# A change to a kernel

A Trainium2 kernel in raw Bass. Each change is traced through the code before it is run; then its result is given, and at the end why.

## The inputs

From the reference program:

~~~python
D_MODEL = 1024
BATCH = 1
SEQ = 512
DEPTH = 1
HEAD_DIM = 64
A_HEADS = 8
A_KV_HEADS = 2
A_WINDOW = 128
B_HEADS = 8
B_KV_GROUPS = 2
CMP_BLOCK = 32
CMP_STRIDE = 16
CMP_HIDDEN = 256
SLC_BLOCK = 64
SLC_TOPK = 16
NSA_WINDOW = 512
NUM_BUCKETS = 32
MAX_DISTANCE = 128
D_FF = 2816
CONV_WIDTH = 3
Q_BLOCK = 128
EPS = 1e-6
NEG = -1e30
BIG = 1e30
A_Q_DIM = A_HEADS * HEAD_DIM
A_KV_DIM = A_KV_HEADS * HEAD_DIM
B_Q_DIM = B_HEADS * HEAD_DIM
B_KV_DIM = B_KV_GROUPS * HEAD_DIM
B_GATE_DIM = 3 * B_HEADS
IN_SPLITS = (A_Q_DIM, A_KV_DIM, A_KV_DIM, B_Q_DIM, B_KV_DIM, B_KV_DIM, B_KV_DIM, B_KV_DIM, B_KV_DIM, B_KV_DIM, B_GATE_DIM, D_MODEL, D_MODEL)
IN_DIM = sum(IN_SPLITS)
IN_OFFSETS = tuple(int(o) for o in np.cumsum(IN_SPLITS)[:-1])
MEM_TOKENS = 256
ROPE_THETA = 10000.0
RMS_EPS = 1e-6
NEG_INF = -1e30
MLA_HEADS = 8
Q_LORA = 256
KV_LORA = 128
MLA_NOPE = 64
MLA_ROPE = 32
MLA_QK = MLA_NOPE + MLA_ROPE
MLA_V = 64
MLA_W = MLA_HEADS * MLA_V
DIFF_HEADS = 4
DIFF_D = 32
def setup_inputs(seed=0):
    out = dict(first_inputs(seed))
    for name, value in second_inputs(seed + 1).items():
        if name != "x":
            out[name + "_2"] = value
    return out
def setup_inputs(seed=0):
    import zlib
    import numpy as np
    out = dict(_drawn_inputs(seed))
    spreads = {}
    factors = {'norm_mix': 8.0,
     'attn_sinks': 8.0,
     'cmp_pos_k': 8.0,
     'norm_ffn': 3.42,
     'conv_b': 6.588,
     'norm_g_2': 8.0,
     'mla_q_norm_g_2': 8.0,
     'mla_kv_norm_g_2': 8.0,
     'mla_qn_g_2': 8.0,
     'mla_kn_g_2': 8.0,
     'diff_qn_g_2': 8.0,
     'diff_kn_g_2': 8.0,
     'diff_lambda_2': 3.683,
     'diff_subln_g_2': 8.0,
     'mem_norm_g_2': 8.0,
     'mem_qn_g_2': 8.0,
     'mem_kn_g_2': 8.0}
    for name, (base, spread) in spreads.items():
        noise = np.random.default_rng([zlib.crc32(name.encode()), seed]).standard_normal(out[name].shape)
        drawn = base * np.exp(spread * noise) if base else spread * noise
        out[name] = __import__('jax').numpy.asarray(drawn.astype(out[name].dtype))
    for name, factor in factors.items():
        out[name] = (out[name] * factor).astype(out[name].dtype)
    return out
~~~

## The kernel

This version passes the check below. Parts that the changes do not touch are left out, as marked.

~~~python
import math
import numpy as np
import concourse.bass as bass
from concourse import mybir
F = mybir.dt.float32
R = mybir.dt.float32r
I32 = mybir.dt.int32
ALU = mybir.AluOpType
ACT = mybir.ActivationFunctionType
AX = mybir.AxisListType
P = 128
SEQ = 512
# ... lines 13 to 15 left out
DH = 64
# ... lines 17 to 32 left out
GC = AHEAD + [u for i in range(-1, 7) for u in fills(i)]
# ... lines 34 to 51 left out
COL = {}
# ... lines 53 to 65 left out
class Chain:
    def __init__(self, eng, sem):
        self.eng, self.sem, self.n = eng, sem, 0
    def link(self, ins):
        self.n += 1
        ins.then_inc(self.sem, 1)
        self.eng.wait_ge(self.sem, self.n)
def build(nc, t, out):
    from contextlib import ExitStack
    ctx = ExitStack()
    with ctx:
        def sb(name, shape, dt=F):
            return ctx.enter_context(nc.sbuf_tensor(name, shape, dt))
        def sem(name):
            return ctx.enter_context(nc.semaphore(name))
        X = sb("X", [P, KT, SEQ])
        FX = sb("FX", [P, 8, SEQ])
# ... lines 83 to 94 left out
        CL = sb("CL", [P, NCOL])
# ... lines 96 to 107 left out
        PS = ctx.enter_context(nc.psum_tensor("PS", [P, 8, SEQ], F))
        tb_dram = nc.dram_tensor("bias_rows", [16, OH], F, kind="Internal").ap()
        bias_a = nc.dram_tensor("bias_a", [NH, P, 256], F, kind="Internal").ap()
        bias_b = nc.dram_tensor("bias_b", [NH, P, SEQ], F, kind="Internal").ap()
        bias_c = nc.dram_tensor("bias_c", [NH, P, CMP_W], F, kind="Internal").ap()
# ... lines 113 to 115 left out
        RT = sb("RT", [P, 10])
# ... lines 117 to 119 left out
        def hi(tile):
            return BHI[:, tile, :] if tile < 24 else HHI[:, tile - 24, :]
        def lo(tile):
            return BLO[:, tile, :] if tile < 24 else HLO[:, tile - 24, :]
        def part(w, tile):
            return (hi, lo)[w](tile)
# ... lines 126 to 133 left out
        ld_x = [sem(f"ld_x{j}") for j in range(4)]
        ld_cols, ld_small, ld_mem, ld_bias = sem("ld_cols"), sem("ld_small"), sem("ld_mem"), [sem("ld_bias0"), sem("ld_bias1")]
        ld_oh, ld_tbl, ld_cmp, st_rows, ld_w2 = sem("ld_oh"), sem("ld_tbl"), sem("ld_cmp"), sem("st_rows"), sem("ld_w2")
        raw_loaded = [sem("raw_loaded0"), sem("raw_loaded1")]
        split_hi, split_lo, unit_used = sem("split_hi"), sem("split_lo"), sem("unit_used")
        consts, dve_step, act_step = sem("consts"), sem("dve_step"), sem("act_step")
        n_sq, n_acc, n_tot, n_rin, n_rstd, n_hi, n_lo, scaled = [sem("norm_" + s) for s in
            ("sq", "acc", "tot", "rin", "rstd", "hi", "lo", "scaled")]
        SCALED = dict(proj=0, merge=11, ffn=19, z=19 + 2 * NF)
        ga_done, ga_sig, ua_half, ua_done, ld_xr = [sem(s) for s in ("ga_done", "ga_sig", "ua_half", "ua_done", "ld_xr")]
        spread, mem_sq = sem("spread"), sem("mem_sq")
        mem_hi, mem_lo = sem("mem_hi"), sem("mem_lo")
        mla_sq = sem("mla_sq")
        oh_mm, oh_ev, tbl_ready = sem("oh_mm"), sem("oh_ev"), sem("tbl_ready")
# ... lines 148 to 153 stand in the diff
            ("gelu_done", "gelu_t", "gelu_copied", "cmp_mm", "cmp_hi", "cmp_lo")]
        merge_act, merge_dve = sem("merge_act"), sem("merge_dve")
        x1_done, x2_done = sem("x1_done"), sem("x2_done")
        ffn_act, ffn_dve = sem("ffn_act"), sem("ffn_dve")
        h_tok, h_sq, h_v, h_rin, h_rs, h_nrm, h_tr, h_hi, h_lo = [sem("head_" + s) for s in
            ("tok", "sq", "v", "rin", "rs", "nrm", "tr", "hi", "lo")]
        z_done, lam_sum, lam_exp, vm_hi, vm_lo = [sem(s) for s in ("z_done", "lam_sum", "lam_exp", "vm_hi", "vm_lo")]
        y_out, stored = sem("y_out"), sem("stored")
        diag = sem("diag")
        ATT = {g: {s: sem(f"{g}_{s}") for s in
                   ("scores", "biased", "exped", "normed", "turned", "p_hi", "p_lo", "pv", "y_f", "y_hi", "y_lo")}
               for g in ("ab", "dm", "mla")}
        dm_sq, dm_tot, dm_rin, dm_rstd, dm_y, dm_hi, dm_lo, k_mm = [sem(s) for s in
            ("dm_sq", "dm_tot", "dm_rin", "dm_rstd", "dm_y", "dm_hi", "dm_lo", "k_mm")]
        DM_ORDER = [("mem", 0), ("diff", 0), ("diff", 1), ("mem", 1), ("diff", 2), ("diff", 3), ("mem", 2), ("mem", 3)]
        CAUSAL = dict(spans=[(0, 128), (0, 256), (0, 384), (0, 512)], place=[(0, 0), (2, 0), (0, 128), (1, 0)],
                      groups=[[1], [0, 2], [3]])
        WITH_CMP = dict(spans=CAUSAL["spans"] + [(0, 32)] * 4,
                        place=CAUSAL["place"] + [(2, 256 + 32 * q_) for q_ in range(4)], groups=[[1, 4, 5, 6, 7], [0, 2], [3]])
        WINDOW = dict(spans=[(0, 128), (0, 256), (128, 256), (256, 256)],
                      place=[(0, 0), (0, 128), (1, 0), (1, 256)], groups=[[0, 1], [2, 3]])
        MEMORY = dict(spans=[(0, 256)] * 4, place=[(0, 0), (0, 256), (1, 0), (1, 256)], groups=[[0, 1], [2, 3]])
# ... lines 176 to 181 stand in the diff
                return GROUP[name][1][m["n"] % 2]
            return PT_AB[m["i"] % 2] if m["i"] else 18
        def causal_kb(kb):
            return kb * P, SEQ
        def window_kb(kb):
            return kb * P, min(SEQ, kb * P + 2 * P)
        def vtok(w, b):
            v = cat(w, V_AT, 3).rearrange("p (t n) -> p t n", t=NT)
            return lambda kb: v[:, kb, b * P:(b + 1) * P]
        ab = []
# ... lines 192 to 209 stand in the diff
        for h in range(4):
            for m in range(2):
                f = 64 * (h % 2) + 32 * m
                rows = slice(f, f + 32)
                dv = [cat(w, DV, 2).rearrange("p (t n) -> p t n", t=NT) for w in (0, 1)]
                dm.append(dict(kind="bias", h=h, q=[part(w, DQ + h // 2)[rows] for w in (0, 1)],
                               k=[part(w, DK + h // 2)[rows] for w in (0, 1)],
                               v=[(lambda kb, w=w, h=h, dv=dv: dv[w][:, kb, (h // 2) * P:(h // 2 + 1) * P]) for w in (0, 1)],
                               nkb=4, kb=causal_kb, b0=[384 - 128 * q_ for q_ in range(4)], scale=32 ** -0.5,
                               y=h, rows=slice(64 * (h % 2), 64 * (h % 2) + 64), ytile=Y_DM + h // 2, ztile=4 + h // 2,
                               bank=6 + h % 2, first=m == 1, last=m == 1, mode=("hold", "sub")[m], diff=True, **CAUSAL))
        for h in range(4):
            rows = slice(64 * (h % 2), 64 * (h % 2) + 64)
            mk = [cat(w, MK, 1).rearrange("p (t n) -> p t n", t=2) for w in (0, 1)]
            mv = [cat(w, MV, 1).rearrange("p (t n) -> p t n", t=2) for w in (0, 1)]
            dm.append(dict(kind="bias", b0=[0, 0, 0, 0], h=h, q=[part(w, MQ + h // 2)[rows] for w in (0, 1)],
                           k=[mk[w][rows, h // 2, :] for w in (0, 1)],
                           v=[(lambda kb, w=w, h=h, mv=mv: mv[w][:, kb, (h // 2) * P:(h // 2 + 1) * P]) for w in (0, 1)],
                           nkb=2, kb=lambda kb: (0, SEQ), scale=64 ** -0.5, y=4 + h, rows=rows,
                           ytile=Y_DM + 2 + h // 2, ztile=6 + h // 2, bank=6 + h % 2, first=True, last=True, **MEMORY))
        dm = [m for n, h in DM_ORDER for m in (dm[2 * h:2 * h + 2] if n == "diff" else dm[8 + h:9 + h])]
        for n, m in enumerate([m for m in dm if m["last"]]):
            m["y"], m["bank"] = n, 6 + n % 2
        mla = []
        for h in range(NH):
            lv = [cat(w, LV, 4).rearrange("p (t n) -> p t n", t=NT) for w in (0, 1)]
            mla.append(dict(kind="bias", q=[part(w, LQ + h)[0:96] for w in (0, 1)],
                            k=[part(w, LK[h])[0:96] for w in (0, 1)],
                            v=[(lambda kb, w=w, h=h, lv=lv: lv[w][:, kb, (h // 2) * P:(h // 2 + 1) * P]) for w in (0, 1)],
                            nkb=4, kb=causal_kb, b0=[384 - 128 * q_ for q_ in range(4)], scale=96 ** -0.5,
                            y=h, rows=slice(64 * (h % 2), 64 * (h % 2) + 64), ytile=LQ + h // 2, ztile=h // 2,
                            bank=6 + h % 2, first=True, last=True, **CAUSAL))
        for maps in (ab, dm, mla):
            n = ng = nt = 0
            s_bank, t_bank = {}, {}
            for i, m in enumerate(maps):
                m["g0"], m["t0"] = ng, nt
                m["s_free"], m["t_free"] = [], []
                for g, qs in enumerate(m["groups"]):
                    b = m["place"][qs[0]][0]
                    m["s_free"].append(s_bank.get(b))
# ... lines 251 to 364 left out
        def _(sp):
            sp.dma_start(RAW[:, 0, :], t["wstream"][0]).then_inc(raw_loaded[0], 16)
            sp.dma_start(TBL[0:NBUCKET, :], t["table"]).then_inc(ld_tbl, 16)
            sp.dma_start(FX[0:NBUCKET + 1, :, :].rearrange("p a b -> p (a b)")[:, 0:OH], t["onehot"]).then_inc(ld_oh, 16)
            sp.dma_start(RAW[:, 1, :], t["wstream"][1]).then_inc(raw_loaded[1], 16)
            sp.dma_start(RW[:, :], bass.AP(t["rows"].tensor, 0, [[0, P], [1, NROW]])).then_inc(ld_small, 16)
            sp.dma_start(POS[:, :], t["pos"]).then_inc(ld_small, 16)
            w = t["wstream"]
            for c in range(2, UNIT["wout"] + 1):
# ... lines 374 to 378 left out
                elif c < UNIT["ua"]:
                    kind, n = GC[c - UNIT["gc"]]
# ... lines 381 to 409 left out
        def _(pool):
# ... lines 411 to 425 left out
            with pool.Fori(1, NU // 2) as i:
                for s in range(2):
                    pool.wait_ge(split_hi, 2 * i + (s + 1))
                    pool.tensor_tensor(WLO[:, s, :], RAW[:, s, :], WHI[:, s, :].bitcast(F), ALU.subtract).then_inc(split_lo, 1)
        @block.scalar
        def _(act):
            chain = Chain(act, act_step)
            def stream(c, n=0, i=0):
# ... lines 434 to 438 left out
                act.activation(WHI[:, c % 2, :], RAW[:, c % 2, :], ACT.Copy).then_inc(split_hi, 1)
            def used(c, n=0, i=0):
                act.wait_ge(unit_used, (c + 1) + n * i)
            def norm_tile(k, i, s, done=None):
# ... lines 443 to 449 left out
                act.activation(tile_at(HHI, i, s), x, ACT.Copy, scale=gain_at(NORM_GAIN[k], i, s)).then_inc(n_hi, 1)
                for m in range(per):
                    act.activation(SQ[(n + m) % 2], x, ACT.Square, scale=gain_at("g_final", i, s) if m else 1.0).then_inc(n_sq, 1)
# ... lines 453 to 462 left out
            for kt in range(KT):
                if kt % 2 == 0:
                    act.wait_ge(ld_x[kt // 2], 16)
                act.activation(HHI[:, kt, :], X[:, kt, :], ACT.Copy, scale=col("g_mix", kt)).then_inc(n_hi, 1)
            stream(1)
            for kt in range(KT):
                if kt == 2:
                    stream(2)
                    act.wait_ge(oh_mm, 1)
                    for b in range(5):
                        a, e = OH * b // 5, OH * (b + 1) // 5
                        ins = act.activation(FX[0:16, :, :].rearrange("p a b -> p (a b)")[:, a:e], PS[0:16, 2 + b, 0:e - a], ACT.Copy)
# ... lines 475 to 479 left out
            act.dma_start(tb_dram, FX[0:16, :, :].rearrange("p a b -> p (a b)")[:, 0:OH]).then_inc(st_rows, 16)
# ... lines 481 to 483 left out
            def bias_spread(h0, off, n, heads=NH):
                return bass.AP(tb_dram.tensor, h0 * OH + off + P - 1, [[OH, heads], [-1, P], [1, n]])
            u = UNIT["proj"]
            for c in range(13):
                if c >= 2:
# ... lines 489 to 495 stand in the diff
                if c in (5, 7):
                    half = (c - 5) // 2 * 4
                    act.dma_start(bias_b[half:half + 4], bias_spread(8 + half, OH_A, SEQ, 4)).then_inc(spread, 16)
                if c in (9, 10):
                    for pg in range(4 * (c - 9), 4 * (c - 9) + 4):
# ... lines 501 to 503 left out
            def bias_load(y):
                h = (y % 8 // 2) + 4 * (y % 2)
                n, src = (256, bias_a) if y < 8 else (SEQ, bias_b)
                act.dma_start(FX[:, 2 + y % 2, 0:n], src[h]).then_inc(ld_bias[y % 2], 16)
            u = UNIT["vtok"]
            act.wait_ge(n_rstd, 1)
            def blocks_high(w):
                act.wait_ge(cb_built, w + 1)
                act.activation(cat(0, CB[w], 4), PB[:, 0:2048], ACT.Copy).then_inc(cb_hi, 1)
# ... lines 513 to 517 left out
            for tk in range(NT):
                act.activation(vh[:, tk, :], PS[:, 4 + tk, 0:384], ACT.Copy, scale=RT[:, tk:tk + 1]).then_inc(v_hi, 1)
            for tk in range(NT):
                ins = act.activation(GATE[:, tk, :], PS[:, 4 + tk, 384:408], ACT.Sigmoid, scale=RT[:, tk:tk + 1])
# ... lines 522 to 535 left out
            def attention(name):
                maps, pts = GROUP[name]
                A = ATT[name]
                for i in range(-1, len(maps) + (3 if name == "dm" else 2)):
# ... lines 540 to 543 left out
                    if 0 <= i - 1 < len(maps) and maps[i - 1].get("mode") != "hold":
# ... lines 545 to 547 left out
                        if name == "ab" and i - 1 == 0:
                            used(gc_unit("cmp", 3))
                        if name == "ab" and i - 1 == 1:
                            act.wait_ge(A["pv"], 1)
                        if name == "ab" and i - 1 == 2:
                            used(gc_unit("cmp", 7))
                        pt = turned_slot(name, m)
                        for g, qs in enumerate(m["groups"]):
                            act.wait_ge(A["turned"], m["t0"] + g + 1)
                            for q in [q for q in qs if q <= 4]:
                                for to, src in turned_aps(m, pt, q, 0):
                                    ins = act.activation(to, src, ACT.Copy)
                            ins.then_inc(A["p_hi"], 1)
                    if name == "ab" and i == LAST_CMP + 2:
                        act.wait_ge(gelu_t, 1)
                        act.activation(FX[:, 7, :], PS[:, 2, :], ACT.Copy).then_inc(gelu_copied, 1)
# ... lines 564 to 572 stand in the diff
                            act.wait_ge(A["biased"], m["g0"] + g + 1)
                            for q in qs:
                                nk = m["spans"][q][1]
                                dst = prob_of(m, q)
                                ins = act.activation(dst, dst, ACT.Exp, bias=stat(m, NMAX)[:, q:q + 1], scale=-1.0,
                                                     accum_out=stat(m, SUM)[:, q:q + 1])
                        if m.get("sink"):
                            ins = act.activation(stat(m, SINK), stat(m, NMAX), ACT.Exp,
                                                 bias=row("sinks", 8)[:, m["h"]:m["h"] + 1])
                        ins.then_inc(A["exped"], 1)
                        if "bias" in m and m["last"] and m["bias"] + 1 < 16 and m["bias"] >= 1:
                            act.wait_ge(A["biased"], m["g0"])
                            bias_load(m["bias"] + 1)
                    if name == "ab":
                        for u in fills(i - 1):
                            stream(gc_unit(*u) + 2)
                    if name == "ab" and i == LAST_CMP + 1:
                        act.activation(FX[:, 6, :], PS[:, 2, :], ACT.Gelu_apprx_tanh).then_inc(gelu_done, 1)
                    if name == "ab" and UA_FILL.get(i - 1, 0) % 2:
                        stream(UNIT["ua"] + UA_FILL[i - 1] // 2 + 2)
                    if name == "ab" and i == 8:
                        for n in range(NH):
                            gate_a(n)
                    if tile is not None:
                        act.wait_ge(dm_y, tile + 1)
                        act.activation(hi(Y_DM + tile), YT, ACT.Copy).then_inc(dm_hi, 1)
                    if 0 <= i - 2 < len(maps) and maps[i - 2]["last"]:
                        m = maps[i - 2]
                        rows, yt = m["rows"], hi(m["ytile"])
                        act.wait_ge(A["pv"], m["n"])
                        if name == "ab":
                            act.activation(yt[rows, :], PS[rows, m["bank"], :], ACT.Copy).then_inc(A["y_hi"], 1)
                        elif m.get("diff"):
                            if m["h"] == 2:
                                act.wait_ge(dm_lo, 1)
                            act.activation(YT[rows, :], PS[rows, m["bank"], :], ACT.Copy).then_inc(A["y_hi"], 1)
# ... lines 609 to 611 left out
                        else:
                            act.wait_ge(A["y_f"], m["yf"])
                            act.activation(yt[rows, :], PS[rows, m["bank"], :], ACT.Copy).then_inc(A["y_hi"], 1)
            attention("ab")
            u = UNIT["merge"]
            for j in range(4):
                s = j % 2
                for e in range(2):
                    act.wait_ge(scaled, SCALED["merge"] + 2 * j + e + 1)
                    act.activation(FX[:, 2 * e + s, :], PS[:, 4 * s + e, :], ACT.Sigmoid).then_inc(merge_act, 1)
# ... lines 622 to 627 left out
                for e in range(2):
                    act.wait_ge(merge_dve, 6 * j + 3 + e)
                    act.activation(hi(14 + 2 * j + e), FX[:, 4 + 2 * e + s, :], ACT.Copy).then_inc(merge_act, 1)
                    act.dma_start(X[:, 2 * j + e, :], t["xT"][:, 2 * j + e, :]).then_inc(ld_xr, 16)
            def memory_high():
                used(UNIT["down"] + 21)
                for kt in range(KT):
                    act.activation(mem_part[0][:, kt, :], memx[:, 256 * kt:256 * kt + 256], ACT.Copy,
                                   scale=col("g_mem", kt)).then_inc(mem_hi, 1)
# ... lines 637 to 648 left out
            def ffn(i):
                for s in range(2):
                    pair = 2 * i + s
                    for e in range(2):
# ... lines 653 to 659 left out
                        act.activation(FX[:, 2 * e + s, :], PS[:, 2 * e + s, :], ACT.Identity,
                                       bias=cv[:, 3:4], scale=cv[:, 2:3]).then_inc(ffn_act, 1)
                    act.wait_ge(ffn_dve, 12 * i + (6 * s + 4))
                    act.activation(FX[:, 4 + s, :], FX[:, 2 + s, :], ACT.Silu).then_inc(ffn_act, 1)
                    act.wait_ge(ffn_dve, 12 * i + (6 * s + 5))
                    dst = hi(s) if isinstance(i, int) else BHI[:, bass.ds(pair, 1), :].rearrange("p a b -> p (a b)")
                    act.activation(dst, FX[:, 6 + s, :], ACT.Copy).then_inc(ffn_act, 1)
# ... lines 667 to 670 left out
            act.dma_start(FX[:, 0:4, :].rearrange("p a b -> p (a b)"), t["memT"]).then_inc(ld_mem, 16)
            stream_and_norm("down", 3, 2, x2_done, 0)
            act.wait_ge(ld_mem, 16)
            act.activation(FX[:, 4:8, :].rearrange("p a b -> p (a b)"), memx, ACT.Square).then_inc(mem_sq, 1)
# ... lines 675 to 677 left out
            def head_evac(k):
# ... lines 679 to 681 left out
                for tk in range(h["nt"]):
                    ins = act.activation(TOK[:, tk * h["n"]:(tk + 1) * h["n"]], PS[:, tk, 0:h["n"]], ACT.Copy,
                                         scale=RT[:, h["rt"] + tk:h["rt"] + tk + 1])
                    ins.then_inc(h_tok, 1)
            def head_square(k):
# ... lines 687 to 690 left out
                if "v" in h:
# ... lines 692 to 694 left out
                    act.activation(v, src, ACT.Copy).then_inc(h_v, 1)
# ... lines 696 to 699 left out
            def head_hi(k):
                h = HEADS[k]
                act.wait_ge(h_tr, k + 1)
                for j, tile in enumerate(h["tiles"]):
# ... lines 704 to 708 left out
                    else:
                        ins = act.activation(hi(tile)[0:w, :], PS[0:w, 4 + j, :], ACT.Copy,
                                             scale=CL[0:w, COL[h["gain_t"]]:COL[h["gain_t"]] + 1] if "gain_t" in h else 1.0)
# ... lines 712 to 735 left out
            act.activation(RSTD, PS[:, 6, :], ACT.Copy).then_inc(n_rstd, 1)
# ... lines 737 to 789 left out
            for z in range(8):
                act.wait_ge(scaled, SCALED["z"] + 1 + ZS.index(f"z{z}"))
                act.activation(FX[:, z, :], FX[:, z, :], ACT.Silu).then_inc(z_done, 1)
# ... lines 793 to 800 left out
            for tk in range(NT):
                act.activation(vh[:, tk, :], PS[:, (3, 4, 5, 2)[tk], :], ACT.Copy).then_inc(vm_hi, 1)
# ... lines 803 to 813 left out
        def _(dve):
            chain = Chain(dve, dve_step)
            link = chain.link
            def norm_tile(k, i, s):
                dve.wait_ge(n_hi, 2 * i + (8 * k + s + 1))
                dve.scalar_tensor_tensor(out=tile_at(HLO, i, s), in0=tile_at(X, i, s), scalar=gain_at(NORM_GAIN[k], i, s),
                                         in1=tile_at(HHI, i, s).bitcast(F), op0=ALU.mult, op1=ALU.subtract).then_inc(n_lo, 1)
# ... lines 821 to 830 left out
            def scale(bank):
                dve.tensor_tensor(PS[:, bank, :], PS[:, bank, :], RSTD, ALU.mult).then_inc(scaled, 1)
# ... lines 833 to 836 left out
            def weight_low(c):
                dve.wait_ge(split_hi, c + 1)
                dve.tensor_tensor(WLO[:, c, :], RAW[:, c, :], WHI[:, c, :].bitcast(F), ALU.subtract).then_inc(split_lo, 1)
            weight_low(0)
            dve.wait_ge(ld_cols, 16)
            for kt in range(KT):
                dve.wait_ge(n_hi, kt + 1)
                dve.scalar_tensor_tensor(out=HLO[:, kt, :], in0=X[:, kt, :], scalar=col("g_mix", kt),
                                         in1=HHI[:, kt, :].bitcast(F), op0=ALU.mult, op1=ALU.subtract).then_inc(n_lo, 1)
# ... lines 846 to 857 left out
            link(dve.tensor_tensor(CL[:, COL["g_2"]:COL["g_2"] + 8], CL[:, COL["g_2"]:COL["g_2"] + 8],
                                   CL[:, COL["g_final"]:COL["g_final"] + 8], ALU.mult))
            dve.wait_ge(n_rstd, 1)
            def low_from_psum(dst_lo, dst_hi, src):
                return dve.tensor_tensor(dst_lo, src, dst_hi.bitcast(F), ALU.subtract)
            for c in range(11):
# ... lines 864 to 870 stand in the diff
                dve.tensor_tensor(FX[:, c - 11, :], PS[:, c % 4, :], RSTD, ALU.mult).then_inc(proj_out, 1)
            dve.memset(MSK[0:31, 0:1], 0.0)
            cb = PB[:, 0:2048].rearrange("p (t g i) -> p t g i", t=16, g=2)
            dve.wait_ge(proj_out, 13)
            link(dve.memset(PB[:, 0:2048], 0.0))
            def blocks(w):
                for g in range(2):
                    rows = slice(64 * g, 64 * g + 64)
                    for par in range(2):
                        src = FX[rows, w, par:par + 1]
                        src = bass.AP(src.tensor, src.offset, [list(src.ap[0]), [2, 16], [16, N_CMP]])
                        pos = CL[rows, COL[("pos_k", "pos_v")[w]] + par:COL[("pos_k", "pos_v")[w]] + 32:2]
# ... lines 883 to 885 left out
            def blocks_low(w):
                dve.wait_ge(cb_hi, w + 1)
                dve.tensor_tensor(cat(1, CB[w], 4), PB[:, 0:2048], cat(0, CB[w], 4).bitcast(F),
                                  ALU.subtract).then_inc(cb_lo, 1)
# ... lines 890 to 897 left out
            for tk in range(NT):
                dve.wait_ge(v_hi, NT + 1)
                dve.scalar_tensor_tensor(out=vl[:, tk, :], in0=PS[:, 4 + tk, 0:384], scalar=RT[:, tk:tk + 1],
                                         in1=vh[:, tk, :].bitcast(F), op0=ALU.mult, op1=ALU.subtract).then_inc(v_lo, 1)
            blocks_low(1)
            dve.wait_ge(cb_built, 2)
            link(dve.memset(FX[:, 0, :], 0.0))
            gate_a(0, gc_unit("ga", 0))
            gate_a(1, gc_unit("ga", 1))
            def biased(A, m):
# ... lines 908 to 917 left out
                for g, qs in enumerate(m["groups"]):
                    dve.wait_ge(A["scores"], m["g0"] + g + 1)
# ... lines 920 to 922 left out
                        ins = dve.tensor_tensor_reduce(prob_of(m, q), PS[:, b, o:o + nk], bias_of(m, q), -m["scale"], init,
                                                       ALU.add, ALU.min, stat(m, NMAX)[:, q:q + 1])
                    ins.then_inc(A["biased"], 1)
            def normed(A, m):
# ... lines 927 to 932 left out
                if "cmp" in m:
                    c4 = stat(m, WT)[:, 4:8]
                    dve.tensor_tensor(c4, c4, GATE[:, :, m["cmp"]], ALU.mult).then_inc(dve_step, 1)
# ... lines 936 to 938 left out
                if "cmp" in m:
# ... lines 940 to 942 left out
                for qs in m["groups"]:
                    for q in qs:
                        if q >= 4:
# ... lines 946 to 948 left out
                            continue
                        ap = prob_of(m, q)
                        w = stat(m, WT)[:, q:q + 1]
                        if m.get("mode") == "sub":
                            o = PB[:, (1 - m["i"] % 2) * 1280:(2 - m["i"] % 2) * 1280][:, m["p"][q]:m["p"][q] + m["spans"][q][1]]
# ... lines 954 to 960 left out
            def attention(name):
                maps, pts = GROUP[name]
                A = ATT[name]
                for i in range(-1, len(maps) + (2 if name == "ab" else 3)):
                    steps = [(biased, i + 1), (normed, i)]
                    for f, j in (steps[::-1] if name == "dm" else steps):
                        if 0 <= j < len(maps):
                            f(A, maps[j])
# ... lines 969 to 976 stand in the diff
                    tile = diff_tile(maps, i - 4)
                    if tile is not None:
                        dve.wait_ge(dm_rstd, tile + 1)
                        link(dve.scalar_tensor_tensor(out=YT, in0=YT, scalar=col("subln"), in1=YSQ,
                                                      op0=ALU.mult, op1=ALU.mult))
                        dve.scalar_tensor_tensor(out=YT, in0=YT, scalar=1.0 - LAM_INIT, in1=FX[:, 4 + tile, :],
                                                 op0=ALU.mult, op1=ALU.mult).then_inc(dm_y, 1)
                    if 0 <= i - 3 < len(maps) and "yf" in maps[i - 3]:
                        m = maps[i - 3]
                        rows = m["rows"]
                        dve.wait_ge(A["y_hi"], m["y"] + 1)
                        low_from_psum(lo(m["ytile"])[rows, :], hi(m["ytile"])[rows, :], PS[rows, m["bank"], :]).then_inc(A["y_lo"], 1)
                    if 0 <= i - 1 < len(maps) and maps[i - 1].get("mode") != "hold":
                        m = maps[i - 1]
                        pt = turned_slot(name, m)
                        for g, qs in enumerate(m["groups"]):
                            dve.wait_ge(A["p_hi"], m["t0"] + g + 1)
                            for q in [q for q in qs if q < 4]:
                                for (to_lo, src), (to_hi, _) in zip(turned_aps(m, pt, q, 1), turned_aps(m, pt, q, 0)):
                                    ins = low_from_psum(to_lo, to_hi, src)
                            ins.then_inc(A["p_lo"], 1)
                    if name == "ab":
# ... lines 999 to 1004 stand in the diff
                            dve.wait_ge(unit_used, UNIT["ua"] + n // 2 + 1)
                        else:
                            dve.wait_ge(ua_half, n // 2 + 1)
                        dve.wait_ge(ga_sig, n + 1)
                        dve.tensor_tensor(X[:, n, :], PS[:, ua_bank(n), :], X[:, n, :], ALU.mult).then_inc(ua_done, 1)
                    if tile is not None:
                        dve.wait_ge(dm_hi, tile + 1)
                        low_from_psum(lo(Y_DM + tile), hi(Y_DM + tile), YT).then_inc(dm_lo, 1)
                    if 0 <= i - 2 < len(maps) and maps[i - 2]["last"]:
                        m = maps[i - 2]
                        rows, yh, yl = m["rows"], hi(m["ytile"]), lo(m["ytile"])
                        ps = PS[rows, m["bank"], :]
                        if name == "ab":
                            dve.wait_ge(A["y_hi"], m["y"] + 1)
                            low_from_psum(yl[rows, :], yh[rows, :], ps).then_inc(A["y_lo"], 1)
                        elif not m.get("diff"):
                            dve.wait_ge(A["pv"], m["n"])
                            dve.tensor_tensor(ps, ps, FX[rows, m["ztile"], :], ALU.mult).then_inc(A["y_f"], 1)
# ... lines 1023 to 1028 left out
            attention("ab")
            def rope_angles():
# ... lines 1031 to 1037 left out
                for n, dst, shift in ((1, COS, 0.25), (2, SIN, 0.0)):
                    turns, r = KR[:, :, 16:32], dst[:, :, 16:32]
                    link(dve.tensor_scalar(turns, ang, 1.0 / (2 * math.pi), shift, ALU.mult, ALU.add))
                    link(dve.tensor_scalar(turns, turns, magic, magic, ALU.add, ALU.subtract))
# ... lines 1042 to 1048 left out
            for j in range(4):
# ... lines 1050 to 1069 left out
                for e in range(2):
                    dve.wait_ge(merge_act, 4 * j + 3 + e)
                    n = 14 + 2 * j + e
                    low_from_psum(lo(n), hi(n), FX[:, 4 + 2 * e + s, :]).then_inc(merge_dve, 1)
            def memory_low():
                for kt in range(KT):
                    dve.wait_ge(mem_hi, kt + 1)
                    dve.scalar_tensor_tensor(out=mem_part[1][:, kt, :], in0=memx[:, 256 * kt:256 * kt + 256],
                                             scalar=col("g_mem", kt), in1=mem_part[0][:, kt, :].bitcast(F),
                                             op0=ALU.mult, op1=ALU.subtract).then_inc(mem_lo, 1)
# ... lines 1080 to 1099 left out
            def ffn(i):
                for s in range(2):
# ... lines 1102 to 1118 left out
                    dve.tensor_tensor(FX[:, 6 + s, :], FX[:, 4 + s, :], FX[:, s, :], ALU.mult).then_inc(ffn_dve, 1)
# ... lines 1120 to 1124 left out
                    low_from_psum(l_, h_, FX[:, 6 + s, :]).then_inc(ffn_dve, 1)
# ... lines 1126 to 1138 left out
            def head_norm(k):
# ... lines 1140 to 1169 left out
                if h["rope"] is not None:
                    o, g, w, f = h["rope"]
                    for tk in range(nt):
# ... lines 1173 to 1175 left out
                        for e in range(2):
                            half = slice(8 * e, 8 * e + 8)
                            dve.tensor_tensor(a[:, half], v[:, half], TURN_C[:, e, tk, None, :].broadcast_to([P, 8, 32]), ALU.mult)
                        for e in range(2):
                            half = slice(8 * e, 8 * e + 8)
# ... lines 1181 to 1262 left out
            def z_scale(z, bank):
                dve.wait_ge(unit_used, UNIT["zq"] + ZQ.index(f"z{z}") + 1)
                dve.tensor_tensor(FX[:, z, :], PS[:, bank, :], RSTD, ALU.mult).then_inc(scaled, 1)
# ... lines 1266 to 1308 left out
            for tk in range(NT):
                dve.wait_ge(vm_hi, tk + 1)
                low_from_psum(vl[:, tk, :], vh[:, tk, :], PS[:, (3, 4, 5, 2)[tk], :]).then_inc(vm_lo, 1)
# ... lines 1312 to 1314 left out
        def _(pe):
# ... lines 1316 to 1343 left out
            for c in range(13):
                if c >= 4:
                    pe.wait_ge(proj_out, c - 3)
# ... lines 1347 to 1380 left out
            def compress(n):
                c, w = gc_unit("cmp", n), n // 4
# ... lines 1383 to 1390 left out
            def gc(kind, n):
                if kind == "ga":
# ... lines 1393 to 1395 left out
            pe.wait_ge(proj_out, 13)
            for kind, n in AHEAD:
                gc(kind, n)
            pe.wait_ge(v_lo, 4)
            pe.wait_ge(v_hi, 5)
            def compressed(step):
                if step == LAST_CMP + 1:
                    pe.wait_ge(gelu_done, 1)
                    for j in range(4):
                        ins = pe.transpose(PS[:, 2, j * P:(j + 1) * P], FX[:, 6, j * P:(j + 1) * P], IDN[:, :])
                    ins.then_inc(gelu_t, 1)
                else:
                    pe.wait_ge(gelu_copied, 1)
                    pe.wait_ge(ld_w2, 16)
                    gt = FX[:, 7, :].rearrange("p (w h n) -> p w h n", w=2, h=2)
                    for c in range(2):
                        pe.matmul(PS[:, 2, 0:P], W2[:, 0, c, :], gt[:, 0, c, :], start=c == 0, stop=c == 1)
                    for g in range(2):
                        for c in range(2):
                            ins = pe.matmul(PS[0:32, 2, P + 64 * g:P + 64 * g + 64], gt[:, 1, c, 64 * g:64 * g + 32],
# ... lines 1416 to 1421 stand in the diff
                        pe.wait_ge(A[name], value)
# ... lines 1423 to 1431 stand in the diff
                pr = prob(m)
                for g, qs in enumerate(m["groups"]):
                    pe.wait_ge(A["normed"], m["t0"] + g + 1)
                    if m["t_free"][g]:
                        pe.wait_ge(A["p_lo"], m["t_free"][g])
                    elif "bias" in m:
                        pe.wait_ge(ga_done, 1 if m.get("sink") else 8)
                    for q in qs:
                        if q >= 4:
                            if q == 4:
                                ins = pe.transpose(PS[:, 5, 256:384], prob_cmp(m), IDN[:, :])
                            continue
                        (b, o), (k0, nk) = m["place"][q], m["spans"][q]
                        for j in range(nk // P):
# ... lines 1446 to 1448 left out
            def values(name, A, m, pts):
# ... lines 1450 to 1462 left out
                if m["first"] and name == "ab" and y > 8:
                    pe.wait_ge(ua_done, y - 8)
                pt = turned_slot(name, m)
                for kb in range(m["nkb"]):
                    q0, q1 = m["kb"](kb)
                    ins = three(PS[:, m["bank"], q0:q1], [m["v"][w](kb) for w in (0, 1)],
                                [turned_block(m, pt, kb, w) for w in (0, 1)],
                                m["first"] and kb == 0, m["last"] and kb == m["nkb"] - 1, skip_group_check=True)
                for q in range(NT if "cmp" in m else 0):
# ... lines 1472 to 1514 left out
            def up_a(A, i):
                if i in UA_FILL:
                    n = UA_FILL[i]
                    c = UNIT["ua"] + n // 2
                    if n == 7:
                        pe.wait_ge(A["biased"], ab[-1]["g1"])
                    else:
                        pe.wait_ge(A["y_lo"], 8 + n)
                    half = 4 * (n % 2)
                    unit_T(c, ua_bank(n), lambda j: (hi(j - half), lo(j - half)),
                           subs=range(half, half + 4)).then_inc(unit_used if n % 2 else ua_half, 1)
# ... lines 1526 to 1530 left out
            for j in range(4):
# ... lines 1532 to 1536 left out
                else:
                    pe.wait_ge(ATT["ab"]["y_lo"], 16)
# ... lines 1539 to 1704 left out
def kernel(**inputs):
# ... lines 1706 to 1720 left out
    qa, ka, va, qb, kc, vc, ksl, vsl, kw, vw, gn, ga, gb = [w[:, off[i]:off[i + 1]] for i in range(13)]
# ... lines 1722 to 1756 left out
    rows = np.concatenate([a["mla_qn_g_2"][0], a["mla_kn_g_2"][0], a["diff_qn_g_2"][0], a["diff_kn_g_2"][0],
# ... lines 1758 to 1774 left out
~~~

## The check

Each version is built for the chip and then run in the instruction-level simulator with its race detector on. The run must end, and the outputs must be finite and agree with the reference within bounds. A version can fail by a data race, a semaphore race, a deadlock, NaN or inf, wrong values, a read of memory that it has not written, or a refusal by the build. The simulator fills memory that was never written with NaN and refuses most reads of bytes that still belong to an earlier tile.

## Change 1, to the kernel above

~~~diff
--- before.py
+++ after.py
@@ -148,6 +148,7 @@
         ang_ready = sem("ang_ready")
         sin_ready = sem("sin_ready")
         proj_hi, proj_out = sem("proj_hi"), sem("proj_out")
+        late_hi, late_lo = sem("late_hi"), sem("late_lo")
         v_hi, v_lo = sem("v_hi"), sem("v_lo")
         cb_built, cb_hi, cb_lo = sem("cb_built"), sem("cb_hi"), sem("cb_lo")
         gelu_done, gelu_t, gelu_copied, cmp_mm, cmp_hi, cmp_lo = [sem(s) for s in
@@ -176,6 +177,10 @@
         V_AT = 11
         PT_AB = (14, 18)
         KC = 0
+        K_AT = {8: (8, 23), 9: (9, 8), 10: (10, 23)}
+        LATE_K = 6
+        def key_raw(tile):
+            return FX[64 * (tile - 9):64 * (tile - 9) + 64, 5, :]
         CB = (18, 14)
         def turned_slot(name, m):
             if name != "ab":
@@ -192,18 +197,17 @@
         heads = [(0, r, g) for r in range(4) for g in range(2)] + [(1, r, g) for r in range(4) for g in range(2)]
         for y, (blk, r, g) in enumerate(heads):
             rows = slice(g * DH, g * DH + DH)
-            q = [part(w, 4 * blk + r)[rows] for w in (0, 1)]
-            base = dict(q=q, y=y, rows=rows, ytile=4 * blk + r, bank=6 + y % 2, bias=y, h=4 * g + r, scale=DH ** -0.5)
+            base = dict(qs=part(g, 4 * blk + r), y=y, rows=rows, ytile=4 * blk + r, bank=6 + y % 2, bias=y, h=4 * g + r, scale=DH ** -0.5)
             if blk == 0:
-                ab.append(dict(base, kind="bias", k=[part(w, 8)[rows] for w in (0, 1)], v=[vtok(w, 0) for w in (0, 1)],
+                ab.append(dict(base, kind="bias", ks=[part(w, K_AT[8][g]) for w in (0, 1)], v=[vtok(w, 0) for w in (0, 1)],
                                nkb=4, kb=window_kb, b0=[128, 0, 0, 0], sink=True, first=True, last=True, **WINDOW))
             else:
                 for b, tile in ((1, 9), (2, 10)):
-                    ab.append(dict(base, kind="bias", k=[part(w, tile)[rows] for w in (0, 1)],
+                    ab.append(dict(base, kind="bias", ks=[part(w, K_AT[tile][g]) for w in (0, 1)],
                                    v=[vtok(w, b) for w in (0, 1)], nkb=4, kb=causal_kb,
                                    b0=[384 - 128 * q_ for q_ in range(4)], gate=12 * g + 3 * r + b,
                                    first=b == 1, last=b == 2, **(WITH_CMP if b == 1 else CAUSAL)))
-                ab[-2].update(cmp=12 * g + 3 * r, kc=[part(w, 22)[rows, KC:KC + 32] for w in (0, 1)])
+                ab[-2].update(cmp=12 * g + 3 * r, kcs=[part(w, 22)[:, KC + 32 * g:KC + 32 * g + 32] for w in (0, 1)])
         DQ, DK, DV, MQ, MK, MV, Y_DM, PT_DM, CQ, CKV = 20, 8, 10, 22, 12, 13, 20, (0, 1280), (16, 15), 14
         LQ, LK, LV, PT_L = 0, (16, 17, 18, 19, 29, 30, 31, 15), 8, (0, 1280)
         dm = []
@@ -489,7 +493,17 @@
                     stream(u + c + 2)
                 if c < 11:
                     act.wait_ge(scaled, c + 1)
-                    act.activation(hi(c), PS[:, c % 4, :], ACT.Copy).then_inc(proj_hi, 1)
+                    ps = PS[:, c % 4, :]
+                    if c < 8:
+                        act.activation(hi(c)[0:64, :], ps[0:64, :], ACT.Copy)
+                        act.activation(lo(c)[64:128, :], ps[64:128, :], ACT.Copy).then_inc(proj_hi, 1)
+                    else:
+                        for g in range(2 if c == 8 else 1):
+                            for half in (slice(0, 64), slice(64, 128)):
+                                ins = act.activation(hi(K_AT[c][g])[half, :], ps[64 * g:64 * g + 64, :], ACT.Copy)
+                        if c > 8:
+                            ins = act.activation(key_raw(c), ps[64:128, :], ACT.Copy)
+                        ins.then_inc(proj_hi, 1)
                 if c == 3:
                     act.wait_ge(st_rows, 16)
                     act.dma_start(bias_a, bias_spread(0, 0, 256)).then_inc(spread, 16)
@@ -564,9 +578,16 @@
                     if name == "ab" and i == LAST_CMP + 3:
                         act.wait_ge(cmp_mm, 1)
                         for g in range(2):
-                            half = slice(64 * g, 64 * g + 64)
-                            ins = act.activation(hi(22)[half, KC:KC + 32], PS[half, 2, 64 * g:64 * g + 32], ACT.Copy)
+                            kc = slice(KC + 32 * g, KC + 32 * g + 32)
+                            for half in (slice(0, 64), slice(64, 128)):
+                                ins = act.activation(hi(22)[half, kc], PS[64 * g:64 * g + 64, 2, 64 * g:64 * g + 32], ACT.Copy)
                         ins.then_inc(cmp_hi, 1)
+                    if name == "ab" and i == LATE_K:
+                        act.wait_ge(A["scores"], ab[8]["g0"])
+                        for ktile in (9, 10):
+                            for half in (slice(0, 64), slice(64, 128)):
+                                ins = act.activation(hi(K_AT[ktile][1])[half, :], key_raw(ktile), ACT.Copy)
+                            ins.then_inc(late_hi, 1)
                     if i + 1 < len(maps):
                         m = maps[i + 1]
                         for g, qs in enumerate(m["groups"]):
@@ -864,7 +885,16 @@
                 dve.wait_ge(unit_used, UNIT["proj"] + c + 1)
                 scale(c % 4)
                 dve.wait_ge(proj_hi, c + 1)
-                low_from_psum(lo(c), hi(c), PS[:, c % 4, :]).then_inc(proj_out, 1)
+                ps = PS[:, c % 4, :]
+                if c < 8:
+                    low_from_psum(hi(c)[64:128, :], hi(c)[0:64, :], ps[0:64, :])
+                    low_from_psum(lo(c)[0:64, :], lo(c)[64:128, :], ps[64:128, :]).then_inc(proj_out, 1)
+                else:
+                    for g in range(2 if c == 8 else 1):
+                        rows = slice(64 * g, 64 * g + 64)
+                        for half in (slice(0, 64), slice(64, 128)):
+                            ins = low_from_psum(lo(K_AT[c][g])[half, :], hi(K_AT[c][g])[rows, :], ps[rows, :])
+                    ins.then_inc(proj_out, 1)
             dve.wait_ge(st_rows, 16)
             for c in (11, 12):
                 dve.wait_ge(unit_used, UNIT["proj"] + c + 1)
@@ -969,8 +999,9 @@
                     if name == "ab" and i == LAST_CMP + 3:
                         dve.wait_ge(cmp_hi, 1)
                         for g in range(2):
-                            half = slice(64 * g, 64 * g + 64)
-                            low_from_psum(lo(22)[half, KC:KC + 32], hi(22)[half, KC:KC + 32], PS[half, 2, 64 * g:64 * g + 32])
+                            rows, kc = slice(64 * g, 64 * g + 64), slice(KC + 32 * g, KC + 32 * g + 32)
+                            for half in (slice(0, 64), slice(64, 128)):
+                                low_from_psum(lo(22)[half, kc], hi(22)[rows, kc], PS[rows, 2, 64 * g:64 * g + 32])
                         for q in range(NT):
                             ins = dve.tensor_copy(v_cmp(q)[32 * q:32 * q + 32, :], PS[0:32, 2, P:2 * P])
                         ins.then_inc(cmp_lo, 1)
@@ -999,6 +1030,15 @@
                         for kind, n in fills(i - 1):
                             if kind == "ga":
                                 gate_a(n, gc_unit("ga", n))
+                    if name == "ab" and i == LATE_K:
+                        for ktile in (9, 10):
+                            dve.wait_ge(late_hi, ktile - 8)
+                            raw = key_raw(ktile)
+                            rows = slice(64 * (ktile - 9), 64 * (ktile - 9) + 64)
+                            for half in (slice(0, 64), slice(64, 128)):
+                                ins = dve.tensor_tensor(lo(K_AT[ktile][1])[half, :], raw, hi(K_AT[ktile][1])[rows, :].bitcast(F),
+                                                        ALU.subtract)
+                            ins.then_inc(late_lo, 1)
                     if name == "ab" and i - 1 in UA_FILL:
                         n = UA_FILL[i - 1]
                         if n % 2:
@@ -1416,6 +1456,8 @@
                                             W2[:, 1, c, 0:64], start=c == 0, stop=c == 1)
                     ins.then_inc(cmp_mm, 1)
             def scores(A, m):
+                if "qs" in m and m["i"] in (10, 11):
+                    pe.wait_ge(late_lo, m["i"] - 9)
                 for g, qs in enumerate(m["groups"]):
                     if m["s_free"][g]:
                         name, value = m["s_free"][g]
@@ -1423,9 +1465,15 @@
                     elif m.get("sink"):
                         pe.wait_ge(ga_done, 2)
                     for q in qs:
+                        (b, o), (k0, nk) = m["place"][q], m["spans"][q]
+                        if "qs" in m:
+                            a = m["qs"][:, q % 4 * P:(q % 4 + 1) * P]
+                            keys = m["kcs"] if q >= 4 else [x[:, k0:k0 + nk] for x in m["ks"]]
+                            pe.matmul(PS[:, b, o:o + nk], a, keys[0], start=True, stop=False)
+                            ins = pe.matmul(PS[:, b, o:o + nk], a, keys[1], start=False, stop=True)
+                            continue
                         a = [x[:, q % 4 * P:(q % 4 + 1) * P] for x in m["q"]]
-                        (b, o), (k0, nk) = m["place"][q], m["spans"][q]
-                        keys = m["kc"] if q >= 4 else [x[:, k0:k0 + nk] for x in m["k"]]
+                        keys = [x[:, k0:k0 + nk] for x in m["k"]]
                         ins = three(PS[:, b, o:o + nk], a, keys, True, True)
                     ins.then_inc(A["scores"], 1)
             def turn(A, m):
~~~

### Trace

1. The hunks, in order.
- Semaphores `late_hi` and `late_lo` are added.
- `K_AT`, `LATE_K = 6` and `key_raw` (slot 5 of `FX`, half 0:64 for tile 9 and 64:128 for tile 10) are added.
- Map dicts: `qs=part(g, tile)`, `ks` over full tiles, and `kcs` in tile 22 at columns 32g to 32g+32.
- ACT projection: stacked q in tiles 0-7, duplicated keys in tiles 8, 23, 9 and 10, and raw keys in `FX`.
- ACT `cmp_hi` writes both halves, and a late block at i=6 writes `hi(8)` and `hi(23)`.
- DVE projection writes the matching low parts.
- DVE `cmp_lo` writes both halves.
- The DVE late block writes `lo(8)` and `lo(23)`.
- PE scores wait for `late_lo` on maps 10 and 11, and use two matmuls over 128 partitions instead of `three` over 64.

2. Arithmetic of stacked q. For c=0, ACT writes `hi(c)[0:64]` from ps rows 0:64, and DVE writes `hi(c)[64:128] = ps[0:64] - hi(c)[0:64]`. So the hi tile holds q-high and q-low of g=0. ACT writes `lo(c)[64:128]` from ps rows 64:128, and DVE writes `lo(c)[0:64] = ps[64:128] - lo(c)[64:128]`. So the lo tile holds both parts for g=1. `part(g, ...)` gives hi for 0 and lo for 1, which matches. With a key duplicated on both halves, contraction over 128 gives (qh+ql)·kh, and the second matmul adds (qh+ql)·kl. This is the full product. Values close.

3. Keys. For c=8, g=0 fills tile 8 and g=1 fills tile 23, both halves each. DVE reads `hi(...)[rows]` with `ps[rows, :]`, both from the same start partition, and writes either half. For c=9, only `ps[0:64]` goes to tile 9, and rows 64:128 go to `FX[0:64, 5]`. For c=10, tile 10 is filled, and rows 64:128 go to `FX[64:128, 5]`. Every score read is of a filled tile, and PE has `pe.wait_ge(proj_out, 13)` ahead of the attention.

4. Does one increment cover the pair of ACT writes? The first activation has none; the second carries `proj_hi`. The Trainium skill's PSUM page calls the ScalarE and VectorE queues strict FIFO, and the two are adjacent on ACT, so the increment on the later one follows the earlier. DVE waits `proj_hi, c + 1` before reading. The bank is reused by PE only after `proj_out`, which is on the last DVE instruction, after ACT's raw copy signalled through `proj_hi`. Closed for c=0, c=7 and c=10.

5. Operand legality. The low subtraction has one PSUM input and one SBUF input, so the one-PSUM-input limit holds. In the late block both inputs are SBUF: `raw` starts at 0 for tile 9 and at 64 for tile 10, and `hi(...)[rows]` starts at the same partition. The Trainium skill's Vector page warns of inputs that start in different quadrants; here they agree. Outputs start at 0 or 64 over 64 partitions. The existing `v_cmp(q)[32 * q:32 * q + 32, :]` copy from `PS[0:32, ...]` already moves between partition ranges.

6. Is slot 5 of `FX` free from c=9 until step 6? Before that, `FX[0:33]` held the one-hot data and `FX[0:16]` the rows stored to DRAM. ACT waits `oh_mm` early and `st_rows, 16` at c=3, both ahead of c=9. Afterwards the printed users are slots 0 and 1 (c=11, 12, blocks, memset), 2 and 3 (`bias_load`), and 6 and 7 (gelu). Slot 5 is next written in the merge, as `FX[:, 4 + 2 * e + s, :]`. Lines such as 920-922 and 540-547 are left out, so a hidden user is not excluded, but no printed line conflicts.

7. Same-engine read of raw: ACT wrote it at c=9 and 10 and reads it at i=6. ACT meanwhile waits `cb_built`, which DVE increments after it waited `proj_hi` 11. The order is explicit. DVE reads raw after that same `proj_hi` wait.

8. Late overwrite of tiles 8 and 23. Maps 0-7 are block 0 with two groups each, so `ab[8]["g0"]` is 16. ACT waits `scores` 16, meaning every read of tiles 8 and 23 by those maps is complete, then writes hi. DVE waits `late_hi` 1 and 2, inheriting that, and writes lo. The readers are map 10 (tile 9, g=1, `K_AT[9][1]`=8) and map 11 (tile 10, g=1, tile 23). They wait `late_lo` 1 and 2. Maps 14 and 15 and later come after on PE. Map 8 and 9 use tiles 9 and 10. Counts agree: each tile increments each semaphore once.

9. Can the ACT wait deadlock? At step 6 ACT would next wait `biased` for map 7, which DVE makes only after `scores` for map 7. So the new wait asks for something needed immediately anyway, except that it asks for both groups before the first exp. DVE `biased(7)` runs both groups before `normed(6)`, and nothing printed there needs exp of map 7. DVE's late block comes after `biased(7)`, `normed(6)` and `p_lo` of map 5; ACT reaches its late block after only `p_hi` of map 5 and the earlier parts of step 6. PE needs `late_lo` only at map 10. No cycle appears; the `s_free` assignments are partly left out.

10. Does the y output overwrite stacked q still needed? This is the new hazard: `y_lo` of a g=0 head writes `lo(ytile)[0:64]`, which now holds q-low of the g=1 head in the same tile. Block 0, first pair: `y_lo` of map 0 is at DVE step 2, and map 1's scores were waited by `biased(1)` at DVE step 0. Middle: `y_lo` of map 6 at step 8 follows `biased(7)` at step 6. Block 1: head g=0 ends at map 9 and is written at step 11; the g=1 head reads lo in maps 10 and 11, and `biased(11)` was at step 10. Last pair: maps 20, 21 then 22, 23; `y_lo` of map 21 is at step 23, after `biased(23)` at step 22. ACT's `y_hi` of g=0 writes `hi[0:64]`, read only by g=0, finished before `pv`. The g=1 `y_hi` writes `hi[64:128]`, also only g=0's. The `y_lo` writes are ordered by `dve.wait_ge(A["scores"], m["g0"] + g + 1)`.

11. Compressed keys. ACT fills both halves of columns 0:32 and 32:64 of `hi(22)` and increments after the last. DVE reads `hi(22)[rows, kc]` after `cmp_hi`, writes both halves of `lo(22)`, then the copies, then `cmp_lo`. Columns 32:64 have no printed owner; the memset of `FX[:, 0, :]` to zero before the `v_cmp` block writes suggests that `v_cmp` lives there. Its definition is left out.

12. Matmul groups. Each q runs start=True/stop=False then start=False/stop=True back to back, so no second group opens in the bank while one is partial. The next `start` clears bits, not data, as the Trainium skill's PSUM page states. Output widths of 32 to 512 remain within a bank. `m["i"]` is already used by `turned_slot`, and the `q`/`k` keys remain for the dm and mla maps.

13. Weighing: no fault is established. The riskiest new access is `y_lo` over the other group's q-low half, closed by DVE's own earlier wait on `scores`. The reuse of tiles 8 and 23 is closed by `late_hi` and `late_lo`. The residual risk is unseen use of `FX` slot 5, tile 23 or columns 32:64 of tile 22. The forecast is a pass.

Verdict before the run: it passes the check (chance of passing: 83 in 100).

### Result

The version passed the check. It also gave the right result on a Trainium2 chip.

## Why change 1 passed

A near version deadlocked:

~~~text
DeadlockException: Deadlock detected!
simulate(): machine quiescent with 26 timeline(s) still parked — deadlock:
  core 0 I-129: parked on SemWait { wait: SyncWait { sync_type: semaphore, id: 117, ant_name: Some("split_lo"), wait_mode: sem_ge_imm, wait_value: Some(36), wait_reg: None }, receive_overhead_ns: 0 }
  core 0 I-2459: parked on SemWait { wait: SyncWait { sync_type: semaphore, id: 221, ant_name: Some("dm_hi"), wait_mode: sem_ge_imm, wait_value: Some(11), wait_reg: None }, receive_overhead_ns: 7 }
[cut]
~~~

From that version to this one:

~~~diff
--- before.py
+++ after.py
@@ -585,7 +585,7 @@
                     if name == "ab" and i == LATE_K:
                         act.wait_ge(A["scores"], ab[8]["g0"])
-                        for tile in (9, 10):
+                        for ktile in (9, 10):
                             for half in (slice(0, 64), slice(64, 128)):
-                                ins = act.activation(hi(K_AT[tile][1])[half, :], key_raw(tile), ACT.Copy)
+                                ins = act.activation(hi(K_AT[ktile][1])[half, :], key_raw(ktile), ACT.Copy)
                             ins.then_inc(late_hi, 1)
                     if i + 1 < len(maps):
@@ -1032,10 +1032,10 @@
                                 gate_a(n, gc_unit("ga", n))
                     if name == "ab" and i == LATE_K:
-                        for tile in (9, 10):
-                            dve.wait_ge(late_hi, tile - 8)
-                            raw = key_raw(tile)
-                            rows = slice(64 * (tile - 9), 64 * (tile - 9) + 64)
+                        for ktile in (9, 10):
+                            dve.wait_ge(late_hi, ktile - 8)
+                            raw = key_raw(ktile)
+                            rows = slice(64 * (ktile - 9), 64 * (ktile - 9) + 64)
                             for half in (slice(0, 64), slice(64, 128)):
-                                ins = dve.tensor_tensor(lo(K_AT[tile][1])[half, :], raw, hi(K_AT[tile][1])[rows, :].bitcast(F),
+                                ins = dve.tensor_tensor(lo(K_AT[ktile][1])[half, :], raw, hi(K_AT[ktile][1])[rows, :].bitcast(F),
                                                         ALU.subtract)
                             ins.then_inc(late_lo, 1)
~~~

The easiest thing to break was a Python name. In DVE's `attention`, `tile = diff_tile(maps, i - 4)` is set early in each trip and tested after the late-key block by `if tile is not None:`, which emits `dve.wait_ge(dm_hi, tile + 1)`. ACT has the same later test, with `act.wait_ge(dm_y, tile + 1)`; its assignment is left out.

The near version looped `for tile in (9, 10):` in both late blocks. At `i == LATE_K` in "ab" the name was left at 10, so DVE emitted a wait for `dm_hi` 11. The message shows exactly `dm_hi` with `wait_value: Some(11)`. ACT likely emitted a wait for `dm_y` 11, whose only printed increment comes from DVE. DVE waits on ACT's `dm_hi`, and neither count can be reached at that point. The `split_lo` 36 wait is likely downstream, since ACT's `split_hi` feeds the splits. `for ktile in (9, 10):` leaves `tile` as `diff_tile` set it. This rule comes from the code and the message.

The data side holds too: `act.wait_ge(A["scores"], ab[8]["g0"])` protects tiles 8 and 23 until 16 score groups are done, and maps 10 and 11 wait for `late_lo` 1 and 2.

The trace in hindsight. The forecast was right. Steps 8 to 10 decided it: reuse of tiles 8 and 23, the wait cycle, and `y_lo` over stacked q. The recount agrees: eight block-0 maps of two groups give 16, and `y_lo` of map 21 at step 23 follows `biased(23)` at step 22. The trace never examined the loop name `ktile` beside the live `tile`, where the near version failed. Step 4 rested on queue order alone, step 6 on left-out users of `FX` slot 5, step 7 on the left-out increment of `cb_built`, step 9 on partly unseen `s_free`, and step 11 on a guess about `v_cmp`. The simulator run and the right result on the chip settle these doubts for this version's outcome.

To carry over. When a block is inserted into a long generator loop, check each new loop variable against names assigned earlier in the trip and read after the block, since a leaked value can emit a wait that nothing satisfies.
